# A change to a kernel

A Trainium2 kernel in Tile for eight cores. Each change is traced through the code before it is run; then its result is given, and at the end why.

## The inputs

From the reference program:

~~~python
D_MODEL = 1024
BATCH = 1
SEQ = 512
DEPTH = 2
N_MEM = 256
HEAD_DIM = 64
ROPE_DIM = HEAD_DIM // 4
ROPE_THETA = 500000.0
RMS_EPS = 1e-6
N_TOK_HEADS = 12
N_MEM_HEADS = 4
MIX_WIDTH = (N_TOK_HEADS + N_MEM_HEADS) * HEAD_DIM
MEM_Q = N_MEM_HEADS * HEAD_DIM
D_FF = ((8 * D_MODEL // 3 + 255) // 256) * 256
Q_BLOCK = 128
DSA_KV_RANK = 128
DSA_NOPE = HEAD_DIM - ROPE_DIM
IDX_HEADS = 8
IDX_DIM = 64
DSA_TOPK_MAX = 256
DSA_COLS = [N_TOK_HEADS * HEAD_DIM, DSA_KV_RANK, ROPE_DIM,
            IDX_HEADS * IDX_DIM, IDX_DIM, IDX_HEADS, MEM_Q]
NSA_GROUPS = 2
NSA_HPG = N_TOK_HEADS // NSA_GROUPS
CMP_LEN = 32
CMP_STRIDE = 16
CMP_HIDDEN = 128
SLC_LEN = 64
SLC_TOP_MAX = 16
WIN = 512
NSA_Q_BLOCK = 64
FORCE_SCORE = 1e9
NSA_KV = NSA_GROUPS * HEAD_DIM
NSA_COLS = [N_TOK_HEADS * HEAD_DIM, NSA_KV, NSA_KV, NSA_KV, NSA_KV, NSA_KV, NSA_KV,
            N_TOK_HEADS * 3, MEM_Q]
N_A = (DEPTH + 1) // 2
N_B = DEPTH // 2
kernel_name = "hybrid_dsa_nsa_memory_trunk"
def setup_float32(seed: int = 0) -> dict:
    key = jax.random.key(0)
    ks = jax.random.split(key, 24)
    def w(k, shape, fan_in):
        return jax.random.normal(k, shape, jnp.float32) * fan_in ** -0.5
    def gain(k, shape):
        return 1.0 + 0.02 * jax.random.normal(k, shape, jnp.float32)
    return {
        "x": jax.random.normal(ks[0], (BATCH, SEQ, D_MODEL), jnp.float32),
        "mem": jax.random.normal(ks[1], (BATCH, N_MEM, D_MODEL), jnp.float32),
        "attn_norm": gain(ks[2], (DEPTH, D_MODEL)),
        "mem_norm": gain(ks[3], (DEPTH, D_MODEL)),
        "ffn_norm": gain(ks[4], (DEPTH, D_MODEL)),
        "final_norm": gain(ks[5], (D_MODEL,)),
        "dsa_w_in": w(ks[6], (N_A, D_MODEL, sum(DSA_COLS)), D_MODEL),
        "dsa_ckv_norm": gain(ks[7], (N_A, DSA_KV_RANK)),
        "dsa_w_uk": w(ks[8], (N_A, DSA_KV_RANK, DSA_NOPE), DSA_KV_RANK),
        "dsa_w_uv": w(ks[9], (N_A, DSA_KV_RANK, HEAD_DIM), DSA_KV_RANK),
        "nsa_w_in": w(ks[10], (N_B, D_MODEL, sum(NSA_COLS)), D_MODEL),
        "nsa_cmp_pos_k": 0.1 * jax.random.normal(ks[11], (N_B, CMP_LEN, HEAD_DIM), jnp.float32),
        "nsa_cmp_pos_v": 0.1 * jax.random.normal(ks[12], (N_B, CMP_LEN, HEAD_DIM), jnp.float32),
        "nsa_cmp_k_w1": w(ks[13], (N_B, CMP_LEN * HEAD_DIM, CMP_HIDDEN), CMP_LEN * HEAD_DIM),
        "nsa_cmp_k_w2": w(ks[14], (N_B, CMP_HIDDEN, HEAD_DIM), CMP_HIDDEN),
        "nsa_cmp_v_w1": w(ks[15], (N_B, CMP_LEN * HEAD_DIM, CMP_HIDDEN), CMP_LEN * HEAD_DIM),
        "nsa_cmp_v_w2": w(ks[16], (N_B, CMP_HIDDEN, HEAD_DIM), CMP_HIDDEN),
        "mem_w_kv": w(ks[17], (DEPTH, D_MODEL, 2 * MEM_Q), D_MODEL),
        "w_o": w(ks[18], (DEPTH, MIX_WIDTH, D_MODEL), MIX_WIDTH),
        "ffn_w_in": w(ks[19], (DEPTH, D_MODEL, 2 * D_FF), D_MODEL),
        "ffn_w_down": w(ks[20], (DEPTH, D_FF, D_MODEL), D_FF),
    }
def setup_float32(seed=0):
    import zlib
    import numpy as np
    out = dict(_drawn_inputs(seed))
    spreads = {}
    factors = {'attn_norm': 2.761,
     'mem_norm': 8.0,
     'ffn_norm': 2.759,
     'final_norm': 7.303,
     'dsa_ckv_norm': 8.0,
     'nsa_cmp_pos_k': 8.0,
     'nsa_cmp_pos_v': 8.0}
    for name, (base, spread) in spreads.items():
        noise = np.random.default_rng([zlib.crc32(name.encode()), seed]).standard_normal(out[name].shape)
        drawn = base * np.exp(spread * noise) if base else spread * noise
        out[name] = __import__('jax').numpy.asarray(drawn.astype(out[name].dtype))
    for name, factor in factors.items():
        out[name] = (out[name] * factor).astype(out[name].dtype)
    return out
def setup_inputs():
    return {k: jnp.asarray(v).astype(jnp.bfloat16) for k, v in setup_float32(0).items()}
~~~

## The kernel

This version passes the check below. Parts that the changes do not touch are left out, as marked.

~~~python
import math
import numpy as np
import ml_dtypes
from concourse import mybir
import concourse.bass as bass
from concourse.kernels.custom_comms.mesh import tile_mesh_allgather_device, tile_mesh_alltoall_device
F32 = mybir.dt.float32
BF = mybir.dt.bfloat16
H16 = mybir.dt.float16
ACT = mybir.ActivationFunctionType
ALU = mybir.AluOpType
AX = mybir.AxisListType
GROUPS = [list(range(8))]
NEG = -1e30
EPS = 1e-6
def input_shard_spec():
    c = ("core_a", "core_b", "hbm")
    return {
        "mem_w_kv": (None, None, c),
        "ffn_w_down": (None, c, None),
    }
def _tables():
    inv = 500000.0 ** (-np.arange(0, 16, 2, dtype=np.float64) / 16)
    ang = np.arange(512, dtype=np.float64)[:, None] * inv[None, :]
    cos, sin = np.cos(ang), np.sin(ang)
    u = np.arange(64)
    tab = np.zeros((8, 128, 40), np.float32)
    for r in range(8):
        t = 128 * (u // 16) + 16 * r + (u % 16)
        for half in range(2):
# ... lines 31 to 36 left out
            v[:, 33] = t - 256 * half
    return tab
def kernel(tc, ins, outs):
    nc = tc.nc
    V, S, P, T, Y = nc.vector, nc.scalar, nc.gpsimd, nc.tensor, nc.sync
    pid = nc.partition_id()
    eye = np.eye(128, dtype=np.float32)
    d_tab = nc.inline_tensor(_tables(), name="tab")
    d_idf = nc.inline_tensor(eye, name="idf")
    rows = np.arange(768)
    ed = (rows[None, :] // 12 == np.arange(64)[:, None]).astype(ml_dtypes.bfloat16)
    en = (np.arange(384)[None, :] // 6 == np.arange(64)[:, None]).astype(ml_dtypes.bfloat16)
    d_ed = nc.inline_tensor(ed, name="ed")
    d_en = nc.inline_tensor(np.concatenate([en, en], 0), name="en")
    pos_row = np.concatenate([np.arange(512, dtype=np.float32), np.arange(32, dtype=np.float32) * 16 + 31])
    d_pos = nc.inline_tensor(np.tile(pos_row[None], (128, 1)), name="posr")
    with tc.sbuf_pool(name="sb", bufs=1) as sb, tc.sbuf_pool(name="rot", bufs=2) as rot, tc.sbuf_pool(name="rot3", bufs=3) as rot3, \
            tc.psum_pool(name="ps", bufs=2) as ps, tc.psum_pool(name="ps1", bufs=1) as ps1, \
            tc.tile_pool(name="dr", bufs=1, space=bass.MemoryType.DRAM) as dr:
        def ptile(tag, shape, dt=F32):
            return ps.tile(shape, dt, name=tag, tag=tag)
        def po(shape, dt=F32):
            return ps1.tile(shape, dt, name="o", tag="o")
        def px(shape, dt=F32):
            return ps1.tile(shape, dt, name="x", tag="x")
        def pt(shape, dt=F32):
            return ptile("t", shape, dt)
        def pS():
            return ptile("S", [128, 2, 512], F32)
        def sbt(name, shape, dt=F32, tag=None):
            return sb.tile(shape, dt, name=name, tag=tag or name)
        warm = sbt("warm", [1, 2])
        V.memset(warm[:], 0.0)
        S.activation(out=warm[:], in_=warm[:], func=ACT.Exp)
        xt = sbt("xt", [64, 1024], BF)
        idf = sbt("idf", [128, 128])
        gall = sbt("gall", [56, 128], BF)
        w0 = sbt("w0", [128, 8, 1828], BF, "win")
        win = ins["dsa_w_in"][0].rearrange("(k p) c -> p k c", p=128)
        def load_x(q, i):
            q.dma_start(out=xt[16 * i:16 * i + 16, :], in_=ins["x"][0][bass.ds(pid * 16 + 128 * i, 16), :])
        S.dma_start(out=idf[:], in_=d_idf[:])
        load_x(Y, 0)
        S.dma_start(out=gall[0:16, :], in_=ins["attn_norm"].rearrange("a (k p) -> (a k) p", p=128))
        load_x(Y, 1)
        load_x(S, 2)
        load_x(Y, 3)
        for kk in range(4):
            Y.dma_start(out=w0[:, 2 * kk:2 * kk + 2, 768:1496], in_=win[:, 2 * kk:2 * kk + 2, 768:1496])
        tab2 = sbt("tab2", [128, 40])
        S.dma_start(out=tab2[:], in_=d_tab[bass.ds(pid, 1)].rearrange("o u c -> (o u) c"))
        tab = tab2[0:64]
        memt = sbt("memt", [128, 2, 1024], BF, "part")
        Y.dma_start(out=memt[:], in_=ins["mem"][0].rearrange("(a p) d -> p a d", p=128))
        posr2 = sbt("posr2", [128, 544])
        Y.dma_start(out=posr2[:], in_=d_pos[:])
        wukv = sbt("wukv", [128, 112], BF)
        Y.dma_start(out=wukv[:, 0:48], in_=ins["dsa_w_uk"][0])
        Y.dma_start(out=wukv[:, 48:112], in_=ins["dsa_w_uv"][0])
        gck = sbt("gck", [64, 128], BF)
        Y.dma_start(out=gck[:], in_=ins["dsa_ckv_norm"][:, :].to_broadcast([64, 128]))
        Y.dma_start(out=gall[16:32, :], in_=ins["mem_norm"].rearrange("a (k p) -> (a k) p", p=128))
        Y.dma_start(out=gall[32:48, :], in_=ins["ffn_norm"].rearrange("a (k p) -> (a k) p", p=128))
        Y.dma_start(out=gall[48:56, :], in_=ins["final_norm"].rearrange("(k p) -> k p", p=128))
        wm = sbt("wm", [128, 2, 8, 64], BF)
        for l in range(2):
            Y.dma_start(out=wm[:, l], in_=ins["mem_w_kv"][l].rearrange("(k p) c -> p k c", p=128))
        Y.dma_start(out=w0[:, :, 0:768], in_=win[:, :, 0:768])
        Y.dma_start(out=w0[:, :, 1496:1752], in_=win[:, :, 1496:1752])
        edt = sbt("edt", [64, 768], BF)
        Y.dma_start(out=edt[:], in_=d_ed[:])
        ent = sbt("ent", [128, 384], BF)
        Y.dma_start(out=ent[:], in_=d_en[:])
        idb = sbt("idb", [128, 128], BF)
        V.tensor_copy(out=idb[:], in_=idf[:])
        idh = sbt("idh", [128, 128], H16)
        V.tensor_copy(out=idh[:], in_=idf[:])
        mh = sbt("mh", [128, 2])
        P.memset(mh[:], -0.5)
        onesb = sbt("onesb", [128, 1], BF)
        P.memset(onesb[:], 1.0)
        zb = sbt("zb", [128, 128], BF)
        P.memset(zb[:], 0.0)
        onesf = sbt("onesf", [64, 128])
        P.memset(onesf[:], 1.0)
        istk = sbt("istk", [128, 64], H16)
        V.tensor_tensor(out=istk[:], in0=idf[:, 0:64], in1=idf[:, 64:128], op=ALU.add)
        i2 = sbt("i2", [64, 128], H16)
        for half in range(2):
            P.tensor_copy(out=i2[:, 64 * half:64 * half + 64], in_=idf[0:64, 0:64])
        def rsqrt(out, v, n):
            P.tensor_tensor(out=out, in0=v, in1=mh[0:v.shape[0], 0:n], op=ALU.pow)
        cos16 = tab[:, 0:16]
        sin16 = tab[:, 16:32]
        def rope(eng, out, src, H, nm):
            t1 = sbt(nm + "a", [64, H, 16], F32)
            t2 = sbt(nm + "b", [64, H, 16], F32)
            cb = cos16.unsqueeze(1).to_broadcast([64, H, 16])
            s0 = sin16[:, 0:8].unsqueeze(1).to_broadcast([64, H, 8])
            s1 = sin16[:, 8:16].unsqueeze(1).to_broadcast([64, H, 8])
            eng.tensor_tensor(out=t1[:], in0=src[:, :, 0:16], in1=cb, op=ALU.mult)
            eng.tensor_tensor(out=t2[:, :, 0:8], in0=src[:, :, 8:16], in1=s0, op=ALU.mult)
            eng.tensor_tensor(out=t2[:, :, 8:16], in0=src[:, :, 0:8], in1=s1, op=ALU.mult)
            eng.tensor_tensor(out=out[:, :, 0:16], in0=t1[:], in1=t2[:], op=ALU.add)
        xps = pt([128, 8, 64], BF)
        for k in range(8):
            T.transpose(xps[:, k, :], xt[0:64, 128 * k:128 * k + 128], idb[0:64, 0:64])
        gps = pt([128, 16], BF)
        T.transpose(gps[:], gall[0:16, :], idb[0:16, 0:16])
        gT = sbt("gT", [128, 56])
        V.tensor_copy(out=gT[:, 0:16], in_=gps[:])
        def gbc(idx, n):
            return gT[:, idx * 8:idx * 8 + 8].unsqueeze(2).to_broadcast([128, 8, n])
        xgf = sbt("xgf", [128, 8, 64])
        V.tensor_tensor(out=xgf[:], in0=xps[:], in1=gbc(0, 64), op=ALU.mult)
        xhl = sbt("xhl", [128, 8, 128], BF)
        S.copy(out=xhl[:, :, 0:64], in_=xgf[:])
        V.tensor_tensor(out=xhl[:, :, 64:128], in0=xgf[:], in1=xhl[:, :, 0:64], op=ALU.subtract)
        ss0 = sbt("ss0", [64, 1])
        junk = sbt("junk", [128, 1024], BF)
        S.activation(out=junk[0:64, :], in_=xt[:], func=ACT.Square, accum_out=ss0[:])
        V.tensor_scalar(out=ss0[:], in0=ss0[:], scalar1=1.0 / 1024, scalar2=EPS, op0=ALU.mult, op1=ALU.add)
        rsqrt(ss0[:], ss0[:], 1)
        rs0 = ss0
        rs8 = sbt("rs8", [64, 1])
        V.tensor_scalar(out=rs8[:], in0=rs0[0:64, :], scalar1=0.125, scalar2=None, op0=ALU.mult)
        xT = sbt("xT0", [128, 8, 64], F32, "xr0")
        S.copy(out=xT[:], in_=xps[:])
        x16 = sbt("x16", [128, 8, 64], H16)
        V.tensor_copy(out=x16[:], in_=xgf[:])
        def comb(out, pst, n, nm):
            tmp = sbt(nm, [64, n])
            S.copy(out=tmp[:], in_=pst[64:128, 0:n])
            V.tensor_tensor(out=out, in0=pst[0:64, 0:n], in1=tmp[:], op=ALU.add)
        p1 = po([128, 216])
        for k in range(8):
            T.matmul(p1[:, 144:216], lhsT=xhl[:, k, :], rhs=w0[:, k, 1424:1496], start=k == 0, stop=k == 7)
# ... lines 174 to 176 left out
        comb(c1[:], p1[:], 216, "c1t")
        V.tensor_scalar(out=c1[:], in0=c1[:], scalar1=rs0[:], scalar2=None, op0=ALU.mult)
        rope(V, c1[:, 144:208].unsqueeze(1), c1[:, 144:208].unsqueeze(1), 1, "rki")
        ks = sbt("ks", [64, 2, 2, 64], H16)
        kin_ = c1[:, 144:208].unsqueeze(1).to_broadcast([64, 2, 64])
        S.copy(out=ks[:, 0], in_=kin_)
        V.tensor_tensor(out=ks[:, 1], in0=kin_, in1=ks[:, 0], op=ALU.subtract)
        kps = pt([128, 2, 64], H16)
        for a in range(2):
            T.transpose(kps[:, a, :], ks[:, a].rearrange("p a d -> p (a d)"), idh[0:64, 0:64])
        kiT = sbt("kiT", [128, 128], H16)
        V.tensor_copy(out=kiT[:], in_=kps[:].rearrange("p a t -> p (a t)"))
        kiAll = sbt("kiAll", [128, 8, 128], H16)
        tile_mesh_allgather_device(tc, kiAll[:], kiT[:], "R p f -> S p R f", replica_groups=GROUPS)
        gps2 = pt([128, 56], BF)
        T.transpose(gps2[:], gall[:], idb[0:56, 0:56])
        S.copy(out=gT[:, 16:56], in_=gps2[:, 16:56])
        ssm = sbt("ssm", [128, 2])
        for a in range(2):
            S.activation(out=junk[:], in_=memt[:, a, :], func=ACT.Square, accum_out=ssm[:, a:a + 1])
        rsm = sbt("rsm", [128, 2])
        P.tensor_scalar(out=rsm[:], in0=ssm[:], scalar1=1.0 / 1024, scalar2=EPS, op0=ALU.mult, op1=ALU.add)
        rsqrt(rsm[:], rsm[:], 2)
        Dm = sbt("Dm", [128, 2, 128], H16)
        for a in range(2):
            S.activation(out=Dm[:, a, :], in_=idf[:], func=ACT.Copy, scale=rsm[:, a:a + 1])
        memT = sbt("memT", [128, 8, 256], H16, "hA0")
        for kk in range(2):
            mp = pS()
            mpv = mp[:].rearrange("p s (k n) -> p (s k) n", n=256)
            for k in range(4):
                for a in range(2):
                    T.matmul(mpv[:, k, 128 * a:128 * a + 128], lhsT=memt[:, a, 128 * (4 * kk + k):128 * (4 * kk + k) + 128], rhs=Dm[:, a, :], start=True, stop=True)
            S.copy(out=memT[:, 4 * kk:4 * kk + 4, :], in_=mpv)
        wmg = sbt("wmg", [128, 8, 2, 64], H16)
        for l in range(2):
            P.tensor_tensor(out=wmg[:, :, l], in0=wm[:, l], in1=gbc(2 + l, 64), op=ALU.mult)
        sg = sbt("sg", [64, 8], H16)
        V.tensor_scalar(out=sg[:], in0=c1[:, 208:216], scalar1=0.0, scalar2=2.0, op0=ALU.is_ge, op1=ALU.mult)
        V.tensor_scalar(out=sg[:], in0=sg[:], scalar1=-1.0, scalar2=None, op0=ALU.add)
        wabs = sbt("wabs", [64, 8])
        V.scalar_tensor_tensor(out=wabs[:], in0=c1[:, 208:216], scalar=8 ** -0.5 * 64 ** -0.5, in1=sg[:], op0=ALU.mult, op1=ALU.mult)
        V.tensor_scalar(out=wabs[:], in0=wabs[:], scalar1=rs0[:], scalar2=None, op0=ALU.mult)
        p2 = px([128, 512])
        for k in range(8):
            T.matmul(p2[:], lhsT=xhl[:, k, :], rhs=w0[:, k, 912:1424], start=k == 0, stop=k == 7)
        qi = sbt("qi", [64, 8, 64])
        comb(qi[:].rearrange("p h d -> p (h d)"), p2[:], 512, "qit")
        rope(V, qi[:], qi[:], 8, "rqi")
        V.tensor_tensor(out=qi[:], in0=qi[:], in1=wabs[:].unsqueeze(2).to_broadcast([64, 8, 64]), op=ALU.mult)
        qs = sbt("qs", [64, 8, 2, 64], H16)
        S.copy(out=qs[:, :, 0, :], in_=qi[:])
        V.tensor_tensor(out=qs[:, :, 1, :], in0=qi[:], in1=qs[:, :, 0, :], op=ALU.subtract)
        qps = pt([128, 8, 64], H16)
        for h in range(8):
            T.transpose(qps[:, h, :], qs[:, h].rearrange("p a d -> p (a d)"), idh[0:64, 0:64])
        qiT = sbt("qiT", [128, 512], H16)
        S.copy(out=qiT[:], in_=qps[:].rearrange("p h d -> p (h d)"))
        wps = pt([128, 8])
        T.matmul(wps[:], lhsT=i2[:], rhs=sg[:], start=True, stop=True)
        wsel = sbt("wsel", [128, 4])
        for half in range(2):
            b = 64 * half
            V.tensor_copy(out=wsel[b:b + 64, :], in_=wps[b:b + 64, :].rearrange("p (a b) -> p a b", b=2)[:, :, half])
        Wd = sbt("Wd", [128, 4, 64], H16)
        V.tensor_tensor(out=Wd[:], in0=istk[:].unsqueeze(1).to_broadcast([128, 4, 64]), in1=wsel[:].unsqueeze(2).to_broadcast([128, 4, 64]), op=ALU.mult)
        ss2 = sbt("ss2", [64, 1])
        S.activation(out=junk[0:64, 0:128], in_=c1[:, 0:128], func=ACT.Square, accum_out=ss2[:])
        rs2 = sbt("rs2", [64, 1])
        V.tensor_scalar(out=rs2[:], in0=ss2[:], scalar1=1.0 / 128, scalar2=EPS, op0=ALU.mult, op1=ALU.add)
        rsqrt(rs2[:], rs2[:], 1)
        ckn = sbt("ckn", [64, 128], H16)
        V.scalar_tensor_tensor(out=ckn[:], in0=c1[:, 0:128], scalar=rs2[:], in1=gck[:], op0=ALU.mult, op1=ALU.mult)
        cps = pt([128, 64], H16)
        T.transpose(cps[:], ckn[:], idh[0:64, 0:64])
        ckT = sbt("ckT", [128, 64], H16)
        S.copy(out=ckT[:], in_=cps[:])
        kvp = po([64, 112])
        T.matmul(kvp[:], lhsT=ckT[:], rhs=wukv[:], start=True, stop=True)
        kv16 = sbt("kv16", [64, 128], H16)
        V.tensor_copy(out=kv16[:, 16:128], in_=kvp[:])
        rope(V, kv16[:, 0:64].unsqueeze(1), c1[:, 128:144].unsqueeze(1), 1, "rkr")
        kvt = pt([128, 64], H16)
        T.transpose(kvt[:], kv16[:], idh[0:64, 0:64])
        pay = sbt("pay", [128, 64], H16)
        S.copy(out=pay[:], in_=kvt[:])
        kvAll = sbt("kvAll", [128, 8, 64], H16)
        tile_mesh_allgather_device(tc, kvAll[:], pay[:], "R p f -> S p R f", replica_groups=GROUPS)
        mq = px([128, 256])
        for k in range(8):
            T.matmul(mq[:], lhsT=wmg[:, k].rearrange("p l c -> p (l c)"), rhs=memT[:, k, :], start=k == 0, stop=k == 7)
        kvm = sbt("kvm", [128, 256], H16)
        S.copy(out=kvm[:], in_=mq[:])
        kvmA = sbt("kvmA", [128, 8, 256], H16)
        tile_mesh_allgather_device(tc, kvmA[:], kvm[:], "R p f -> S p R f", replica_groups=GROUPS)
        cb = sbt("cb", [64, 512])
        V.tensor_scalar(out=cb[:], in0=posr2[0:64, 0:512], scalar1=tab[:, 32:33], scalar2=NEG, op0=ALU.is_gt, op1=ALU.mult)
        cb2 = sbt("cb2", [128, 256])
        V.tensor_scalar(out=cb2[:], in0=posr2[:, 0:256], scalar1=tab2[:, 33:34], scalar2=NEG, op0=ALU.is_gt, op1=ALU.mult)
        kin1 = kiAll[:, :, 0:64].rearrange("d r (i p) -> d i r p", i=4)
        kin2 = kiAll[:, :, 64:128].rearrange("d r (i p) -> d i r p", i=4)
        R = []
        lps = [pS(), pS()]
        for hp in range(4):
            lp = lps[hp // 2][:, hp % 2, :]
            T.matmul(lp, lhsT=qiT[:, 128 * hp:128 * hp + 128], rhs=kin1, start=True, stop=False)
            T.matmul(lp, lhsT=qiT[:, 128 * hp:128 * hp + 128], rhs=kin2, start=False, stop=True)
            r = rot3.tile([128, 2, 512], H16, name="R%d" % hp, tag="npT" if hp % 2 else "npp")
            S.activation(out=r[:, 0], in_=lp, func=ACT.Relu)
            V.scalar_tensor_tensor(out=r[:, 1], in0=lp, scalar=0.0, in1=r[:, 0], op0=ALU.max, op1=ALU.subtract)
            R.append(r)
        hps = [po([128, 256]), px([128, 256])]
        for half in range(2):
            b = 64 * half
            for hp in range(4):
                for a in range(2):
                    T.matmul(hps[half][b:b + 64, :], lhsT=Wd[:, hp, :], rhs=R[hp][:, a, 256 * half:256 * half + 256], start=hp + a == 0, stop=hp + a == 4)
        sc2 = sbt("sc2", [128, 256])
        for half in range(2):
            b = 64 * half
            V.tensor_tensor(out=sc2[b:b + 64, :], in0=hps[half][b:b + 64, :], in1=cb2[b:b + 64, :], op=ALU.add)
        sps = pt([64, 512])
        for hp in range(4):
# ... lines 300 to 302 left out
        S.copy(out=sp1[:], in_=sps[:])
        sc = cb
        P.tensor_tensor(out=sc[:], in0=sp1[:], in1=cb[:], op=ALU.add)
# ... lines 306 to 317 left out
        q16 = sbt("q16", [64, 1024], H16, "q16")
        S.activation(out=q16[:, 0:512], in_=p3[0:64, 0, :], func=ACT.Identity, scale=rs8[:])
        S.activation(out=q16[:, 512:1024], in_=p3[0:64, 1, :], func=ACT.Identity, scale=rs8[:])
        qh = q16[:, 0:768].rearrange("p (h d) -> p h d", d=64)
        rope(P, qh, qh, 12, "rq")
# ... lines 323 to 325 left out
        qT = sbt("qT", [64, 64, 12], H16)
        S.copy(out=qT[:], in_=qtp[:].rearrange("d h t -> d t h"))
        qTf = qT[:].rearrange("d t h -> d (t h)")
        def mem_values(l):
            vm = sbt("vm%d" % l, [128, 2, 4, 64], H16)
            vp = pt([128, 2, 4, 64], H16)
            for c in range(2):
                for h in range(4):
                    T.transpose(vp[:, c, h, :], kvmA[64 * l:64 * l + 64, 4 + h, 128 * c:128 * c + 128], idh[64 * l:64 * l + 64, 64 * l:64 * l + 64])
            S.copy(out=vm[:], in_=vp[:])
            return vm
        def stage_a(tile):
            subs, n, nr = tile["subs"], len(tile["subs"]), tile["rows"]
            sp = pS()
            tile["scores"](sp)
            mn = rot3.tile([128, 2, 2], F32, name="amn")
            for m, (off, nk) in enumerate(subs):
                if nk == 128 * tile["same"] and m:
                    continue
                if tile["same"]:
                    V.tensor_reduce(out=mn[0:nr, :, 0:n], in_=sp[0:nr, :, 0:n * nk].rearrange("p s (m k) -> p s m k", m=n), axis=AX.X, op=ALU.max, negate=True)
                else:
                    V.tensor_reduce(out=mn[0:nr, :, m], in_=sp[0:nr, :, off:off + nk], axis=AX.X, op=ALU.max, negate=True)
            pp = rot3.tile([128, 2, 512], H16, name="npp", tag="npp")
            ls = rot3.tile([128, 2, 2], F32, name="als")
            for s in range(2):
                for m, (off, nk) in enumerate(subs):
                    S.activation(out=pp[0:nr, s, off:off + nk], in_=sp[0:nr, s, off:off + nk], func=ACT.Exp, bias=mn[0:nr, s, m:m + 1], accum_out=ls[0:nr, s, m:m + 1])
            rl = rot3.tile([128, 2, 2], F32, name="arl")
            V.reciprocal(out=rl[0:nr, :, 0:n], in_=ls[0:nr, :, 0:n])
            if tile.get("gate") is not None:
                V.tensor_tensor(out=rl[0:nr, :, 0:n], in0=rl[0:nr, :, 0:n], in1=tile["gate"], op=ALU.mult)
            D = rot3.tile([128, 2, 2, 128], H16, name="nD", tag="nD")
            for s in range(2):
                for m in range(n):
                    if s:
                        S.activation(out=D[0:nr, s, m, 0:nr], in_=idh[0:nr, 0:nr], func=ACT.Copy, scale=rl[0:nr, s, m:m + 1])
                    else:
                        V.tensor_scalar(out=D[0:nr, s, m, 0:nr], in0=idh[0:nr, 0:nr], scalar1=rl[0:nr, s, m:m + 1], scalar2=None, op0=ALU.mult)
            tile["pp"], tile["D"] = pp, D
        def stage_b(tile):
            pp, D, nr = tile["pp"], tile["D"], tile["rows"]
            pT = rot3.tile([128, 2, 4, 128], H16, name="npT", tag="npT")
            for s in range(2):
                tp = pt([128, 4, 128])
                nb = 0
                for m, (off, nk) in enumerate(tile["subs"]):
                    for b in range(nk // 128):
                        T.matmul(tp[:, nb, 0:nr], lhsT=pp[0:nr, s, off + 128 * b:off + 128 * b + 128], rhs=D[0:nr, s, m, 0:nr], start=True, stop=True)
                        nb += 1
                (S.copy if s else V.tensor_copy)(out=pT[:, s, 0:nb, 0:nr], in_=tp[:, 0:nb, 0:nr])
            tile["pv"](pT)
            if "done" in tile:
                tile["done"]()
        def pipeline(tiles):
            prev = None
            for tile in tiles:
                if "before" in tile:
                    tile["before"]()
                stage_a(tile)
                if prev is not None:
                    stage_b(prev)
                prev = tile
            stage_b(prev)
        def mem_tile(l, qmv, oT, vm):
# ... lines 391 to 394 left out
            qm = sbt("qm%d" % l, [128, 4, 64], H16)
            S.copy(out=qm[b0:b0 + 64], in_=mt[b0:b0 + 64])
            def scores(sp):
                for h in range(4):
                    c = 64 * (h % 2)
                    T.matmul(sp[c:c + 64, h // 2, 0:256], lhsT=qm[b0:b0 + 64, h, :], rhs=kvmA[b0:b0 + 64, h, :], start=True, stop=True)
            def pv(pT):
                op = pt([128, 2, 128])
                for pr in range(2):
                    for c in range(2):
                        T.matmul(op[:, pr, :], lhsT=vm[:, c, 2 * pr:2 * pr + 2, :].rearrange("p a d -> p (a d)"), rhs=pT[:, pr, c, :], start=c == 0, stop=c == 1)
                for half in range(2):
                    b = 64 * half
                    S.copy(out=oT[b:b + 64, 6:8, :], in_=op[b:b + 64, :, b:b + 64])
            return {"subs": ((0, 256),), "same": 2, "rows": 128, "scores": scores, "pv": pv}
        oT0 = sbt("oT0", [128, 8, 64], H16)
        vm0 = mem_values(0)
        mt0 = mem_tile(0, q16[:, 768:1024], oT0, vm0)
        vm1 = mem_values(1)
        def gate(dst, src):
            P.tensor_copy(out=dst, in_=src)
# ... lines 416 to 418 left out
        def load_wo(l, after):
            w = sbt("wo%d" % l, [128, 8, 1024], BF, "wo")
            gate(w[0:1, 0, 0:1], after)
            Y.dma_start(out=w[:], in_=ins["w_o"][l].rearrange("(k p) c -> p k c", p=128))
            wo.append(w)
# ... lines 424 to 439 left out
        load_ffn(0, kvmA[0:1, 0, 0:1])
        wn = sbt("wn", [128, 8, 1828], BF, "win")
        wv = ins["nsa_w_in"][0].rearrange("(k p) c -> p k c", p=128)
        w1 = sbt("w1", [128, 2, 16, 128], BF)
        w2 = sbt("w2", [128, 2, 64], BF)
        pe = sbt("pe", [32, 2, 64], BF)
        gate(wn[0:1, 0, 768:769], kvmA[0:1, 0, 0:1])
        Y.dma_start(out=wn[:, :, 768:1572], in_=wv[:, :, 768:1572])
        for kv, nm in enumerate(("k", "v")):
            Y.dma_start(out=w2[:, kv, :], in_=ins["nsa_cmp_%s_w2" % nm][0])
            Y.dma_start(out=pe[:, kv, :], in_=ins["nsa_cmp_pos_%s" % nm][0])
        def load_w1(after):
            for kv in range(2):
                gate(w1[0:1, kv, 0, 0:1], after)
            for kv, nm in enumerate(("k", "v")):
                Y.dma_start(out=w1[:, kv], in_=ins["nsa_cmp_%s_w1" % nm][0].rearrange("(q p) h -> p q h", p=128))
        def load_wn(after):
            for c in (0, 1572):
                gate(wn[0:1, 0, c:c + 1], after)
            Y.dma_start(out=wn[:, :, 0:768], in_=wv[:, :, 0:768])
            Y.dma_start(out=wn[:, :, 1572:1828], in_=wv[:, :, 1572:1828])
        HS = (slice(0, 32), slice(32, 64))
        def rstd(sq, n, nm):
            sp = px([64, 1])
            for k in range(8):
                T.matmul(sp[0:n, :], lhsT=sq[:, k, :], rhs=onesb[:], start=k == 0, stop=k == 7)
            rs = sbt(nm + "rs", [64, 1])
            V.tensor_scalar(out=rs[0:n, :], in0=sp[0:n, :], scalar1=1.0 / 1024, scalar2=EPS, op0=ALU.mult, op1=ALU.add)
            rsqrt(rs[0:n, :], rs[0:n, :], 1)
            return rs
        def gained(out, xT, gi):
            V.tensor_tensor(out=out, in0=xT, in1=gbc(gi, 32), op=ALU.mult)
        def warmup(src, rhs, n):
            wp = pt([64, 512])
            m = src.shape[-1]
            for _ in range(n):
                T.matmul(wp[0:m, :], lhsT=src, rhs=rhs, start=True, stop=True)
        def mix(l, h, oT, xin):
            pp = px([128, 8, 32])
            for m in range(8):
                for kk in range(8):
                    T.matmul(pp[:, m, :], lhsT=wo[l][:, kk, 128 * m:128 * m + 128], rhs=oT[:, kk, HS[h]], start=kk == 0, stop=kk == 7)
            nm = "f%d%d" % (l, h)
            xa = sbt(nm + "xa", [128, 8, 32], F32, "xa%d" % h)
            V.tensor_tensor(out=xa[:], in0=xin, in1=pp[:], op=ALU.add)
            sq = sbt(nm + "sq", [128, 8, 32], BF, "nsq%d" % h)
            S.activation(out=sq[:], in_=xa[:], func=ACT.Square)
            xg = sbt(nm + "xg", [128, 8, 32], F32, "nxg%d" % h)
            gained(xg[:], xa[:], 4 + l)
            rs = rstd(sq, 32, nm)
            dg = sbt(nm + "dg", [32, 32], F32, "fdg%d" % h)
            V.tensor_scalar(out=dg[:], in0=idf[0:32, 0:32], scalar1=rs[0:32, :], scalar2=None, op0=ALU.mult)
            bps = px([128, 32])
            T.matmul(bps[:], lhsT=onesf[0:32, :], rhs=dg[:], start=True, stop=True)
            hT = sbt(nm + "h", [128, 8, 32], BF, "fh%d" % h)
            V.tensor_tensor(out=hT[:], in0=xg[:], in1=bps[:].unsqueeze(1).to_broadcast([128, 8, 32]), op=ALU.mult)
            hA = sbt("hA%d%d" % (l, h), [128, 8, 8, 32], BF, "hA%d" % h)
            tile_mesh_allgather_device(tc, hA[:].rearrange("p r k t -> p r (k t)"), hT[:].rearrange("p k t -> p (k t)"), "R p f -> S p R f", replica_groups=GROUPS)
            return xa, hA
        def ffn_send(l, h, hA):
            a = sbt("a%d%d" % (l, h), [128, 3, 256], BF, "ffa%d" % h)
            for c in range(3):
                n = 128 if c < 2 else 96
                gp = pS()
                for gu in range(2):
                    for k in range(8):
                        T.matmul(gp[0:n, gu, 0:256], lhsT=wg[l][:, gu, k, 128 * c:128 * c + n], rhs=hA[:, :, k, :], start=k == 0, stop=k == 7)
                th = rot.tile([128, 256], F32, name="fth")
                S.activation(out=th[0:n, :], in_=gp[0:n, 0, 0:256], func=ACT.Tanh, scale=0.5)
                s1 = rot.tile([128, 256], F32, name="fs1")
                V.scalar_tensor_tensor(out=s1[0:n, :], in0=th[0:n, :], scalar=1.0, in1=gp[0:n, 0, 0:256], op0=ALU.add, op1=ALU.mult)
                V.scalar_tensor_tensor(out=a[0:n, c, :], in0=s1[0:n, :], scalar=0.5, in1=gp[0:n, 1, 0:256], op0=ALU.mult, op1=ALU.mult)
            part = sbt("part%d%d" % (l, h), [128, 8, 8, 32], BF, ("part", "part2")[h])
            for mm in range(4):
                dp = (px if mm % 2 else po)([128, 2, 256])
                for q in range(2):
                    m = 2 * mm + q
                    for c in range(3):
                        n = 128 if c < 2 else 96
                        T.matmul(dp[:, q, :], lhsT=wd[l][0:n, c, 128 * m:128 * m + 128], rhs=a[0:n, c, :], start=c == 0, stop=c == 2)
                src = dp[:].rearrange("p q (s u) -> p s q u", u=32)
                (S.copy if mm % 2 else V.tensor_copy)(out=part[:, :, 2 * mm:2 * mm + 2, :], in_=src)
            rcv = sbt("rcv%d%d" % (l, h), [128, 8, 256], BF, ("rcv", "rcv2")[h])
            tile_mesh_alltoall_device(tc, rcv[:], part[:].rearrange("p s m u -> p s (m u)"), replica_groups=GROUPS)
            return part, rcv
        def ffn_recv(l, h, xa, part, rcv):
            if h and not l:
                warmup(part[:, 0, 0, :], wd[l][:, 0, 0:512], 12)
            yp = pt([128, 8, 32])
            for r in range(8):
                T.matmul(yp[:].rearrange("p k t -> p (k t)"), lhsT=idb[:], rhs=rcv[:, r, :], start=r == 0, stop=r == 7)
            xb = sbt("xb%d%d" % (l, h), [128, 8, 32], F32, "xb%d" % h)
            V.tensor_tensor(out=xb[:], in0=xa[:], in1=yp[:], op=ALU.add)
            return xb
        Vd = sbt("Vd", [128, 4, 2, 64], H16)
        vN = sbt("vN", [128, 4, 8, 16], H16)
        P.tensor_copy(out=vN[64:128], in_=kvAll[64:128].rearrange("d r (i p) -> d i r p", i=4))
        vp = pt([128, 4, 64], H16)
        for i in range(4):
            T.transpose(vp[:, i], vN[64:128, i].rearrange("d r p -> d (r p)"), idh[64:128, 64:128])
        S.copy(out=Vd[:], in_=vp[:].unsqueeze(2).to_broadcast([128, 4, 2, 64]))
        kn = kvAll[0:64].rearrange("d r (i p) -> d i r p", i=4)
        OO = []
        mc0 = sbt("mc0", [64, 128], BF)
        V.tensor_scalar(out=mc0[:], in0=posr2[0:64, 0:128], scalar1=tab[:, 32:33], scalar2=NEG, op0=ALU.is_gt, op1=ALU.mult)
        st = [None, None]
        def dsa_tile(iis):
            subs = []
            off = 0
            for i in iis:
                subs.append((off, 128 * i + 128))
                off += 128 * i + 128
            def scores(sp):
                for s in range(2):
                    for i, (o, nk) in zip(iis, subs):
                        cols = slice(192 * i + 96 * s, 192 * i + 96 * s + 96)
                        T.matmul(sp[0:96, s, o:o + nk], lhsT=qTf[:, cols], rhs=kn[:, 0:i + 1], start=True, stop=False)
                        T.matmul(sp[0:96, s, o:o + nk], lhsT=edt[:, cols], rhs=Mb[:, 0:nk] if i else mc0[:], start=False, stop=True)
            def pv(pT):
                if iis[0] % 2 == 0:
                    OO.append(po([128, 2, 2, 96]))
                for s in range(2):
                    n = 0
                    for i in iis:
                        for b in range(i + 1):
                            T.matmul(OO[i // 2][:, i % 2, s, :], lhsT=Vd[:, b].rearrange("p a d -> p (a d)"), rhs=pT[:, s, n, 0:96], start=b == 0, stop=b == i)
                            n += 1
            return {"subs": tuple(subs), "same": iis[0] + 1 if len(iis) == 1 else 0, "rows": 96, "scores": scores, "pv": pv}
        def dsa_half(h):
            Of = OO[h][:].rearrange("p a s n -> p (a s n)")
            for par in range(2):
                b = 64 * par
                src = Of[b:b + 64, :].rearrange("d (t hp q) -> d hp t q", hp=6, q=2)[:, :, :, par]
                (S.copy if par else V.tensor_copy)(out=oT0[b:b + 64, 0:6, HS[h]], in_=src)
            st[h] = mix(0, h, oT0, xT[:, :, HS[h]])
        pipeline([dsa_tile((0,)), mt0])
        mvp = pt([64, 128])
        T.matmul(mvp[:], lhsT=idf[64:128, 64:128], rhs=m8[64:128, :], start=True, stop=True)
        mg = sbt("mg", [64, 128])
        V.tensor_tensor(out=mg[:], in0=mvp[:], in1=m8[0:64, ::-1], op=ALU.max)
        thr = sbt("thr", [64, 1])
        V.tensor_reduce(out=thr[:], in_=mg[:], axis=AX.X, op=ALU.min)
        V.tensor_scalar(out=thr[:], in0=thr[:], scalar1=-1e29, scalar2=None, op0=ALU.max)
        Mb = sbt("Mb", [64, 512], BF)
        V.tensor_scalar(out=Mb[:], in0=sc[:], scalar1=thr[:], scalar2=NEG, op0=ALU.is_lt, op1=ALU.mult)
# ... lines 585 to 590 left out
        for h in range(2):
            pr.append(ffn_send(0, h, st[h][1]))
            if h:
                load_wo(1, pr[1][1][0:1, 0, 0:1])
                load_ffn(1, pr[1][1][0:1, 0, 0:1])
            else:
                load_wn(pr[0][1][0:1, 0, 0:1])
        xb = [ffn_recv(0, h, st[h][0], *pr[h]) for h in range(2)]
        rc = sbt("rc", [128, 2, 8, 10], H16)
        for kv in range(2):
            for half in range(2):
                pp = pt([128, 32], BF)
                T.transpose(pp[64 * half:64 * half + 64, :], pe[:, kv, :], idb[0:32, 0:32])
                for ab in range(2):
                    S.copy(out=rc[64 * half:64 * half + 64, kv, :, 8 + ab],
                           in_=pp[64 * half:64 * half + 64, :].rearrange("d (ab p h) -> d ab p h", ab=2, h=2)[:, ab, :, half])
        mcb = sbt("mcb", [128, 544], BF)
        V.tensor_scalar(out=mcb[:], in0=posr2[:], scalar1=tab2[:, 32:33], scalar2=NEG, op0=ALU.is_gt, op1=ALU.mult)
        hn = sbt("hn", [128, 8, 64], H16)
        sq1 = sbt("sq1", [128, 8, 64], BF)
        for h in range(2):
            gained(hn[:, :, HS[h]], xb[h][:], 1)
            S.activation(out=sq1[:, :, HS[h]], in_=xb[h][:], func=ACT.Square)
        rs1 = rstd(sq1, 64, "n1")
        rsq = sbt("rsq", [64, 1])
        V.tensor_scalar(out=rsq[:], in0=rs1[:], scalar1=0.125, scalar2=None, op0=ALU.mult)
        rsg = sbt("rsg", [64, 1])
        V.tensor_scalar(out=rsg[:], in0=rs1[:], scalar1=0.5, scalar2=None, op0=ALU.mult)
        def proj(dst, lo, n):
            for k in range(8):
                T.matmul(dst, lhsT=hn[:, k, :], rhs=wn[:, k, lo:lo + n], start=k == 0, stop=k == 7)
# ... lines 622 to 624 left out
        cdup = sbt("cdup", [64, 4, 2, 64], H16)
        S.activation(out=cdup[:], in_=kp[0:64, 0, 0:256].rearrange("p (a d) -> p a d", d=64).unsqueeze(2).to_broadcast([64, 4, 2, 64]), func=ACT.Copy, scale=rs1[:])
        nk16 = sbt("nk16", [64, 512], H16)
        V.tensor_scalar(out=nk16[:, 0:256], in0=kp[0:64, 0, 256:512], scalar1=rs1[:], scalar2=None, op0=ALU.mult)
        S.activation(out=nk16[:, 256:512], in_=kp[0:64, 1, 0:256], func=ACT.Copy, scale=rs1[:])
        gsb = sbt("gsb", [64, 36])
        S.activation(out=gsb[:], in_=kp[0:64, 1, 256:292], func=ACT.Tanh, scale=rsg[:])
        ct = pt([128, 2, 2, 64], H16)
        for kv in range(2):
            for g in range(2):
                T.transpose(ct[:, kv, g, :], cdup[:, 2 * kv + g].rearrange("p a d -> p (a d)"), idh[0:64, 0:64])
        for kv in range(2):
            for half in range(2):
                b = 64 * half
                src = ct[b:b + 64, kv].rearrange("d g (i p h) -> d p (g i) h", i=4, h=2)[:, :, :, half]
                (S.copy if half else V.tensor_copy)(out=rc[b:b + 64, kv, :, 0:8], in_=src)
        ap_ = px([128, 2, 2, 10])
        for kv in range(2):
            for ab in range(2):
                for q in range(8):
                    T.matmul(ap_[:, kv, ab, :], lhsT=w1[:, kv, 8 * ab + q, :], rhs=rc[:, kv, q, :], start=q == 0, stop=q == 7)
        AB = sbt("AB", [128, 2, 2, 10])
        V.tensor_copy(out=AB[:], in_=ap_[:])
        ABA = sbt("ABA", [128, 8, 40], F32, "qit")
        tile_mesh_allgather_device(tc, ABA[:], AB[:].rearrange("p a b c -> p (a b c)"), "R p f -> S p R f", replica_groups=GROUPS)
        bia = sbt("bia", [128, 2])
        V.tensor_tensor(out=bia[:], in0=AB[:, :, 0, 8], in1=AB[:, :, 1, 9], op=ALU.add)
        kv4 = nk16[:].rearrange("p (b x h d) -> p b x h d", b=2, x=2, d=64)[:, :, 0]
        t1 = sbt("rk1", [64, 2, 2, 16])
        t2 = sbt("rk2", [64, 2, 2, 16])
        def b4(ap, n):
            return ap.unsqueeze(1).unsqueeze(1).to_broadcast([64, 2, 2, n])
        V.tensor_tensor(out=t1[:], in0=kv4[:, :, :, 0:16], in1=b4(cos16, 16), op=ALU.mult)
        V.tensor_tensor(out=t2[:, :, :, 0:8], in0=kv4[:, :, :, 8:16], in1=b4(sin16[:, 0:8], 8), op=ALU.mult)
        V.tensor_tensor(out=t2[:, :, :, 8:16], in0=kv4[:, :, :, 0:8], in1=b4(sin16[:, 8:16], 8), op=ALU.mult)
        V.tensor_tensor(out=kv4[:, :, :, 0:16], in0=t1[:], in1=t2[:], op=ALU.add)
        kt = pt([128, 4, 64], H16)
        for b in range(4):
            T.transpose(kt[:, b, :], nk16[:, 128 * b:128 * b + 128], idh[0:64, 0:64])
        pay1 = sbt("pay1", [128, 4, 64], H16)
        V.tensor_copy(out=pay1[:], in_=kt[:])
        kvA = sbt("kvA", [128, 8, 256], H16, "rcv")
        tile_mesh_allgather_device(tc, kvA[:], pay1[:].rearrange("p b t -> p (b t)"), "R p f -> S p R f", replica_groups=GROUPS)
        V.tensor_scalar(out=gsb[:], in0=gsb[:], scalar1=0.5, scalar2=0.5, op0=ALU.mult, op1=ALU.add)
        gd = dr.tile([2, 384, 3], F32, name="gd")
        for g in range(2):
# ... lines 671 to 680 left out
        S.activation(out=nq[:, 768:1024], in_=qp[0:64, 1, 256:512], func=ACT.Copy, scale=rsq[:])
        S.activation(out=nqv[:, 0], in_=qp[0:64, 0, 0:384].rearrange("p (j d) -> p j d", d=64), func=ACT.Copy, scale=rsq[:])
        S.activation(out=nqv[:, 1, 0:2], in_=qp[0:64, 0, 384:512].rearrange("p (j d) -> p j d", d=64), func=ACT.Copy, scale=rsq[:])
        S.activation(out=nqv[:, 1, 2:6], in_=qp[0:64, 1, 0:256].rearrange("p (j d) -> p j d", d=64), func=ACT.Copy, scale=rsq[:])
# ... lines 685 to 687 left out
        V.tensor_copy(out=nqr[:], in_=nq[:, 0:768])
        rope(V, nqr[:].rearrange("p (h d) -> p h d", d=64), nq[:, 0:768].rearrange("p (h d) -> p h d", d=64), 12, "rnq")
        qTn = []
        for nm, src in (("qTr", nqr), ("qTc", nq)):
# ... lines 692 to 711 left out
        OG = []
        def nsa_score(dst, g, i, br):
            b0 = 64 * g
            cols = slice(96 * i, 96 * i + 96)
            T.matmul(dst, lhsT=qTr[b0:b0 + 64, cols], rhs=kvn[b0:b0 + 64, 2 * br, 0:i + 1], start=True, stop=False)
            T.matmul(dst[:, 128 * i:128 * i + 128], lhsT=ent[b0:b0 + 64, cols], rhs=mcb[b0:b0 + 64, 128 * i:128 * i + 128], start=False, stop=True)
        def nsa_pv(pT, s, n, g, i, br):
            for b in range(i + 1):
                T.matmul(OG[i // 2][:, g, i % 2, :], lhsT=Vn[:, br, b, g].rearrange("p a d -> p (a d)"), rhs=pT[:, s, n + b, 0:96], start=br + b == 0, stop=br == 1 and b == i)
        def nsa_pair(i):
            nk = 128 * i + 128
            def scores(sp):
                for g in range(2):
                    for br in range(2):
                        nsa_score(sp[0:96, g, nk * br:nk * br + nk], g, i, br)
            def pv(pT):
                if i == 0:
                    OG.append(po([128, 2, 2, 96]))
                for g in range(2):
                    for br in range(2):
                        nsa_pv(pT, g, br * (i + 1), g, i, br)
            return {"subs": ((0, nk), (nk, nk)), "same": i + 1, "rows": 96, "scores": scores, "pv": pv, "gate": grow[:, :, i, 1:3]}
        def nsa_tile(g, i):
            nk = 128 * i + 128
            def scores(sp):
                for br in range(2):
                    nsa_score(sp[0:96, br, 0:nk], g, i, br)
            def pv(pT):
                if g == 0 and i == 2:
                    OG.append(po([128, 2, 2, 96]))
                for br in range(2):
                    nsa_pv(pT, br, 0, g, i, br)
            return {"subs": ((0, nk),), "same": i + 1, "rows": 96, "scores": scores, "pv": pv, "gate": grow[:, g, i, 1:3].unsqueeze(2)}
# ... lines 745 to 755 left out
        V.tensor_tensor(out=gx[:], in0=pf, in1=pf, op=ALU.mult)
        V.tensor_scalar(out=gx[:], in0=gx[:], scalar1=0.044715, scalar2=1.0, op0=ALU.mult, op1=ALU.add)
        V.tensor_tensor(out=gx[:], in0=gx[:], in1=pf, op=ALU.mult)
        S.activation(out=gx[:], in_=gx[:], func=ACT.Tanh, scale=math.sqrt(2 / math.pi))
        gy = sbt("gy", [128, 2, 2, 31], H16)
        V.scalar_tensor_tensor(out=gy[:].rearrange("p a g c -> p (a g c)"), in0=gx[:], scalar=1.0, in1=pf, op0=ALU.add, op1=ALU.mult)
# ... lines 762 to 795 left out
        def cmp_T(ph):
            tcp = pt([31, 8, 96], H16)
            for a in range(8):
                T.transpose(tcp[:, a, :], ph[:, a, :], idh[0:96, 0:96])
            S.copy(out=pcT[:].rearrange("p g i n -> p (g i) n"), in_=tcp[:])
        st1 = [None, None]
        oS = sbt("oS", [128, 1, 6, 64], F32, "xhl")
        def nsa_evac(h):
            for par in range(2):
                b = 64 * par
                for g in range(2):
                    src = OG[h][b:b + 64, g].rearrange("d a n -> d (a n)").rearrange("d (t hp q) -> d hp t q", hp=3, q=2)[:, :, :, par]
                    (S.copy if par else V.tensor_copy)(out=oS[b:b + 64, 0, 3 * g:3 * g + 3, HS[h]], in_=src)
        def nsa_half(h):
            oc = px([128, 2, 192])
            for g in range(2):
                T.matmul(oc[:, g], lhsT=vcd[:, g].rearrange("p a d -> p (a d)"),
                         rhs=pcT[:, g, 2 * h:2 * h + 2, :].rearrange("p a n -> p (a n)"), start=True, stop=True)
            for par in range(2):
                b = 64 * par
                for g in range(2):
                    src = oc[b:b + 64, g].rearrange("d (t hp q) -> d hp t q", hp=3, q=2)[:, :, :, par]
                    hs = (slice(b, b + 64), slice(3 * g, 3 * g + 3), HS[h])
                    V.tensor_tensor(out=oT1[hs], in0=oS[hs[0], 0, hs[1], hs[2]], in1=src, op=ALU.add)
            st1[h] = mix(1, h, oT1, xb[h][:])
# ... lines 821 to 826 left out
        def fin():
            nsa_evac(1)
            nsa_half(1)
# ... lines 830 to 851 left out
~~~

## The check

Each version is built for the chip and then run in the instruction-level simulator with its race detector on. The run must end, and the outputs must be finite and agree with the reference within bounds. A version can fail by a data race, a semaphore race, a deadlock, NaN or inf, wrong values, a read of memory that it has not written, or a refusal by the build. The simulator fills memory that was never written with NaN and refuses most reads of bytes that still belong to an earlier tile. Tile gives a tile its slot at its first write; tiles of one tag take their slots in the order in which the code first writes them, while other ready work may be reordered; a deadlock over slots is found when the kernel is built.

## Change 1, to the kernel above

~~~diff
--- before.py
+++ after.py
@@ -111,21 +111,19 @@
         V.tensor_copy(out=idb[:], in_=idf[:])
         idh = sbt("idh", [128, 128], H16)
         V.tensor_copy(out=idh[:], in_=idf[:])
-        mh = sbt("mh", [128, 2])
+        mh = sbt("mh", [128, 1])
         P.memset(mh[:], -0.5)
         onesb = sbt("onesb", [128, 1], BF)
         P.memset(onesb[:], 1.0)
-        zb = sbt("zb", [128, 128], BF)
-        P.memset(zb[:], 0.0)
-        onesf = sbt("onesf", [64, 128])
-        P.memset(onesf[:], 1.0)
+        ones128 = sbt("ones128", [128, 128], BF)
+        P.memset(ones128[:], 1.0)
         istk = sbt("istk", [128, 64], H16)
         V.tensor_tensor(out=istk[:], in0=idf[:, 0:64], in1=idf[:, 64:128], op=ALU.add)
         i2 = sbt("i2", [64, 128], H16)
         for half in range(2):
             P.tensor_copy(out=i2[:, 64 * half:64 * half + 64], in_=idf[0:64, 0:64])
         def rsqrt(out, v, n):
-            P.tensor_tensor(out=out, in0=v, in1=mh[0:v.shape[0], 0:n], op=ALU.pow)
+            P.tensor_tensor(out=out, in0=v, in1=mh[0:v.shape[0], 0:1].to_broadcast([v.shape[0], n]), op=ALU.pow)
         cos16 = tab[:, 0:16]
         sin16 = tab[:, 16:32]
         def rope(eng, out, src, H, nm):
@@ -482,20 +480,31 @@
             nm = "f%d%d" % (l, h)
             xa = sbt(nm + "xa", [128, 8, 32], F32, "xa%d" % h)
             V.tensor_tensor(out=xa[:], in0=xin, in1=pp[:], op=ALU.add)
+            n = 256 + 64 * h
+            hT = sbt(nm + "h", [128, n], BF, "fh%d" % h)
+            gained(hT[:, 0:256].rearrange("p (k t) -> p k t", t=32), xa[:], 4 + l)
+            if h:
+                S.copy(out=hT[:, 256:320].bitcast(F32), in_=rsn[l][:])
+            hA = sbt("hA%d%d" % (l, h), [128, 8, n], BF, "hA%d" % h)
+            tile_mesh_allgather_device(tc, hA[:], hT[:], "R p f -> S p R f", replica_groups=GROUPS)
             sq = sbt(nm + "sq", [128, 8, 32], BF, "nsq%d" % h)
             S.activation(out=sq[:], in_=xa[:], func=ACT.Square)
-            xg = sbt(nm + "xg", [128, 8, 32], F32, "nxg%d" % h)
-            gained(xg[:], xa[:], 4 + l)
-            rs = rstd(sq, 32, nm)
-            dg = sbt(nm + "dg", [32, 32], F32, "fdg%d" % h)
-            V.tensor_scalar(out=dg[:], in0=idf[0:32, 0:32], scalar1=rs[0:32, :], scalar2=None, op0=ALU.mult)
-            bps = px([128, 32])
-            T.matmul(bps[:], lhsT=onesf[0:32, :], rhs=dg[:], start=True, stop=True)
-            hT = sbt(nm + "h", [128, 8, 32], BF, "fh%d" % h)
-            V.tensor_tensor(out=hT[:], in0=xg[:], in1=bps[:].unsqueeze(1).to_broadcast([128, 8, 32]), op=ALU.mult)
-            hA = sbt("hA%d%d" % (l, h), [128, 8, 8, 32], BF, "hA%d" % h)
-            tile_mesh_allgather_device(tc, hA[:].rearrange("p r k t -> p r (k t)"), hT[:].rearrange("p k t -> p (k t)"), "R p f -> S p R f", replica_groups=GROUPS)
-            return xa, hA
+            sp = px([128, 32])
+            for k in range(8):
+                T.matmul(sp[:], lhsT=ones128[:], rhs=sq[:, k, :], start=k == 0, stop=k == 7)
+            rs = sbt(nm + "rs", [128, 32], F32, "frs%d" % h)
+            V.tensor_scalar(out=rs[:], in0=sp[:], scalar1=1.0 / 1024, scalar2=EPS, op0=ALU.mult, op1=ALU.add)
+            rsqrt(rs[:], rs[:], 32)
+            hv = hA[:, :, 0:256].rearrange("p r (k t) -> p r k t", t=32)
+            if h:
+                rsA = sbt("rsA%d" % l, [128, 8, 32], F32, "rsA")
+                tile_mesh_allgather_device(tc, rsA[:], rs[:], "R p f -> S p R f", replica_groups=GROUPS)
+                rsv[l] = [hA[:, :, 256:320].bitcast(F32), rsA[:]]
+            else:
+                rsn[l] = rs
+            return xa, hv
+        rsn = [None, None]
+        rsv = [None, None]
         def ffn_send(l, h, hA):
             a = sbt("a%d%d" % (l, h), [128, 3, 256], BF, "ffa%d" % h)
             for c in range(3):
@@ -504,11 +513,15 @@
                 for gu in range(2):
                     for k in range(8):
                         T.matmul(gp[0:n, gu, 0:256], lhsT=wg[l][:, gu, k, 128 * c:128 * c + n], rhs=hA[:, :, k, :], start=k == 0, stop=k == 7)
-                th = rot.tile([128, 256], F32, name="fth")
-                S.activation(out=th[0:n, :], in_=gp[0:n, 0, 0:256], func=ACT.Tanh, scale=0.5)
-                s1 = rot.tile([128, 256], F32, name="fs1")
-                V.scalar_tensor_tensor(out=s1[0:n, :], in0=th[0:n, :], scalar=1.0, in1=gp[0:n, 0, 0:256], op0=ALU.add, op1=ALU.mult)
-                V.scalar_tensor_tensor(out=a[0:n, c, :], in0=s1[0:n, :], scalar=0.5, in1=gp[0:n, 1, 0:256], op0=ALU.mult, op1=ALU.mult)
+                rb = rsv[l][h][0:n]
+                gr = rot.tile([128, 8, 32], F32, name="fgr")
+                V.tensor_tensor(out=gr[0:n], in0=gp[0:n, 0, 0:256].rearrange("p (r t) -> p r t", t=32), in1=rb, op=ALU.mult)
+                th = rot.tile([128, 8, 32], F32, name="fth")
+                S.activation(out=th[0:n], in_=gr[0:n], func=ACT.Tanh, scale=0.5)
+                ur = sbt("fur%d%d%d" % (l, h, c), [128, 8, 32], F32, "fur")
+                V.tensor_tensor(out=ur[0:n], in0=gp[0:n, 1, 0:256].rearrange("p (r t) -> p r t", t=32), in1=rb, op=ALU.mult)
+                V.scalar_tensor_tensor(out=gr[0:n], in0=th[0:n], scalar=1.0, in1=gr[0:n], op0=ALU.add, op1=ALU.mult)
+                V.scalar_tensor_tensor(out=a[0:n, c, :].rearrange("p (r t) -> p r t", t=32), in0=gr[0:n], scalar=0.5, in1=ur[0:n], op0=ALU.mult, op1=ALU.mult)
             part = sbt("part%d%d" % (l, h), [128, 8, 8, 32], BF, ("part", "part2")[h])
             for mm in range(4):
                 dp = (px if mm % 2 else po)([128, 2, 256])
~~~

### Trace

1. The diff, in order.
- `mh` shrinks from [128, 2] to [128, 1]. `zb` and `onesf` go, and `ones128` [128, 128] BF arrives.
- `rsqrt` takes in1 as `mh[0:rows, 0:1]` broadcast to n columns.
- In `mix`, `hT` becomes [128, n] with n = 256 or 320. It holds ungained-by-rs data, and for h = 1 also 64 bf16 columns of bits from `rsn[l]`. `hA` becomes [128, 8, n], and its gather moves up. `xg`, `dg`, `bps` and the `rstd` call go. `sp` [128, 32] takes PSUM tag "x", `rs` is [128, 32] under "frs0/1", and `rsA` gets a third gather for h = 1.
- `rsn` and `rsv` are Python lists filled by `mix`.
- In `ffn_send`, `gr` (rot), `th` (rot) and `ur` (tag "fur") apply the scale after the matmul. `fs1` goes.

2. The constants. Who writes `mh` before its first read? `P.memset(mh[:], -0.5)` covers its one column. The calls are `rsqrt(ss0, ss0, 1)`, `rsqrt(rsm, rsm, 2)` with [128, 1] broadcast to [128, 2], `rstd` with [0:n, 1], and the new one with n = 32. All operands are SBUF tiles on GpSimd, which is legal there. A step-0 in1 on `P` also appears in the `wmg` product through `gbc`. Reading one element repeatedly stays inside the row.

3. Removed names. `onesf` was read only in the `bps` matmul, which is gone. `zb` has no reader in any printed line; whether one of the omitted lines reads it cannot be seen. `fs1`, `xg` and `dg` have no printed reader left. `rstd` remains for `rs1`.

4. The sum of squares. `T.matmul(sp[:], lhsT=ones128[:], rhs=sq[:, k, :], start=k == 0, stop=k == 7)` has K = 128, M = 128, N = 32. The result sp[p, t] is the sum over q and k of sq[q, k, t], the same for every p, so 1024 terms are summed for each token. At k = 0 the start flag clears the bank's bits, k = 1 to 6 add, and k = 7 ends. Thirty-two fp32 columns lie within one bank. `ones128` is memset in full. The scale 1/1024 plus EPS and power -0.5 reproduce the earlier rs, now replicated on partitions.

5. Tag "x" has one slot. Does `sp` wait on something that waits on it? In `mix` the order is `pp`, the V add into `xa`, then `sp`. The add is the last reader of `pp`, and `sq` depends on `xa`. The V `tensor_scalar` then reads `sp`, which frees it. The removed order was `pp`, `sp`, `bps`, so one tenant fewer follows. No cycle forms, and Tile's semaphores keep the V read behind matmul k = 7.

6. The payload. For h = 0, `gained(hT[:, 0:256]...)` writes all 256 columns in k, t order. For h = 1, n = 320: columns 0 to 255 by `gained`, then `hT[:, 256:320].bitcast(F32)` gives 64 × 2 = 128 bytes = 32 fp32, from byte 512, a multiple of 4. `rsn[l][:]` is [128, 32] fp32, so the shapes agree. All 320 columns are written before the gather reads `hT[:]`. Is `rsn[l]` set? `mix(l, 0)` sets it in its else branch, and `mix(0, 1)` comes from `dsa_half(1)`. `nsa_half(1)` is in `fin`, and the call of `nsa_half(0)` is in omitted lines.

7. The received view. Each rank's row in `hA` is 320 × 2 = 640 bytes; rank 7 starts at 4480 and its fp32 part at 4992, divisible by 4. `hA[:, :, 256:320].bitcast(F32)` is [128, 8, 32] with row step 160 fp32. A gather moves bits without dtype change, so bf16 patterns that look odd are not computed on. `hv[:, :, k, :]` is [128, 8, 32], rank then token, 256 columns, the order that the old `hA[:, :, k, :]` had.

8. Which rs meets which half? `rsv[l] = [hA[:, :, 256:320]..., rsA]`. Entry 0 is carried by the half-1 gather and holds each rank's half-0 rs; entry 1 is the half-1 rs from `rsA`. In `ffn_send(l, 0)` the matmul reads hA0 and `rb` comes from hA1; for h = 1 `rb` is rsA. Index [h] selects correctly, and rank and token order match the matmul columns.

9. Is `rsv[l]` filled before `ffn_send(l, 0)`? For l = 0 the loop `for h in range(2): pr.append(ffn_send(0, h, st[h][1]))` contains no `mix`, yet trip h = 1 needs `st[1]`, so `mix(0, 1)` was traced before trip 0. For l = 1 the calls stand in omitted lines; only `nsa_half(1)` inside `fin` is printed, ahead of the omitted tail. That remains unseen.

10. The gating arithmetic. gr = g·rs from PSUM with `rb` in SBUF, one PSUM input per VectorE instruction, within the limit of the Trainium skill's PSUM page. th = tanh(0.5·gr); gr becomes (th + 1)·gr; a = 0.5·gr·ur with ur = u·rs. That is silu(g·rs)·(u·rs), which equals the old result because the scale is constant over the contraction. In-place `gr` has identical in and out patterns, so no shifted overlap arises. Chunk c = 2 uses n = 96 in `rb`, `gr`, `th`, `ur` and `a`, and the consumers read `a[0:n]` with the same n.

11. Rotation. `fgr` has two slots: c = 0, 1, 2 use slots 0, 1, 0, the third after c = 0's last multiply. `fur` has one slot: c = 1's write waits for c = 0's final multiply, an earlier V instruction that depends only on `th` from ScalarE. `th` reads only `gr` of its own chunk, and its slot, one of two, is when reused freed by an earlier chunk's V multiply. No cycle closes. All reads of gp stay within the two-slot "S" tag and its dependencies.

12. Reuse across layers. `hA1` of layer 0 is held until the last `rb` read of `ffn_send(0, 0)` and its own matmuls; layer 1 writes it after layer 0's sends and receives. `rsA` and `frs0` follow the same course. `frs0`'s reader is the S.copy of the same layer's h = 1, so the layer-1 tenant comes later. The third gather depends on `rs` and on no later instruction.

13. Precision and space. `hT` is rounded to bf16 before rather than after the row scale; relative rounding is alike and PSUM holds fp32. New bytes: hA1 1024, rsA 1024, fur 1024, frs 256, fh1 128. Removed: nxg 2048, fdg 256, onesf 512; `fgr` replaces `fs1` at equal size, and `ones128` replaces `zb`. The net is near 0.6 KiB, small growth.

14. Weighing. No printed step yields a fault. The riskiest new access is the bitcast read of half-0 scales out of the half-1 gather; it closes on `S.copy(out=hT[:, 256:320].bitcast(F32), in_=rsn[l][:])` and on the order of step 9. Left open are the omitted layer-1 calls and any hidden reader of `zb`. The forecast is a pass.

Verdict before the run: it passes the check (chance of passing: 80 in 100).

### Result

The version produced NaN or inf.

~~~text
concourse.bass_interp.WorkerFailure: Worker process crashed during simulation: 3 (exit code 1)
Worker 3 raised bass_rust.NonfiniteError: f01h_911 has 128 nan elements, 0.3125%
~~~

## Trying a fix

Worker 3 reports `f01h_911`, the half-1 `hT` of layer 0, with 128 nan elements, 0.3125%. That share makes 40960 elements, exactly 128 × 320 read as bf16. `S.copy(out=hT[:, 256:320].bitcast(F32), in_=rsn[l][:])` puts each finite fp32 scale into two bf16 columns. The low 16 mantissa bits become a bf16 element of their own, and are NaN when they have the form 0x7f81 or 0xff81 and up. `ones128` makes a token's scale equal on all partitions, so one such token likely gives the 128. The declaration of the mixed payload as BF set it off; step 7 took the gather as indifferent to these patterns. The send tile and the received tile, for both layers, need an element type under which the scales and the packed activations are all finite. Fp32 supplies it: a finite bf16 in the high half fixes a finite exponent. Rounding the scales would lose bits.

~~~diff
--- before.py
+++ after.py
@@ -481,10 +481,10 @@
             xa = sbt(nm + "xa", [128, 8, 32], F32, "xa%d" % h)
             V.tensor_tensor(out=xa[:], in0=xin, in1=pp[:], op=ALU.add)
-            n = 256 + 64 * h
-            hT = sbt(nm + "h", [128, n], BF, "fh%d" % h)
-            gained(hT[:, 0:256].rearrange("p (k t) -> p k t", t=32), xa[:], 4 + l)
+            n = 128 + 32 * h
+            hT = sbt(nm + "h", [128, n], F32, "fh%d" % h)
+            gained(hT[:, 0:128].bitcast(BF).rearrange("p (k t) -> p k t", t=32), xa[:], 4 + l)
             if h:
-                S.copy(out=hT[:, 256:320].bitcast(F32), in_=rsn[l][:])
-            hA = sbt("hA%d%d" % (l, h), [128, 8, n], BF, "hA%d" % h)
+                S.copy(out=hT[:, 128:160], in_=rsn[l][:])
+            hA = sbt("hA%d%d" % (l, h), [128, 8, n], F32, "hA%d" % h)
             tile_mesh_allgather_device(tc, hA[:], hT[:], "R p f -> S p R f", replica_groups=GROUPS)
             sq = sbt(nm + "sq", [128, 8, 32], BF, "nsq%d" % h)
@@ -496,9 +496,9 @@
             V.tensor_scalar(out=rs[:], in0=sp[:], scalar1=1.0 / 1024, scalar2=EPS, op0=ALU.mult, op1=ALU.add)
             rsqrt(rs[:], rs[:], 32)
-            hv = hA[:, :, 0:256].rearrange("p r (k t) -> p r k t", t=32)
+            hv = hA[:, :, 0:128].bitcast(BF).rearrange("p r (k t) -> p r k t", t=32)
             if h:
                 rsA = sbt("rsA%d" % l, [128, 8, 32], F32, "rsA")
                 tile_mesh_allgather_device(tc, rsA[:], rs[:], "R p f -> S p R f", replica_groups=GROUPS)
-                rsv[l] = [hA[:, :, 256:320].bitcast(F32), rsA[:]]
+                rsv[l] = [hA[:, :, 128:160], rsA[:]]
             else:
                 rsn[l] = rs
~~~

The gather now reads 128 or 160 fp32 words per partition, all finite; the matmuls see only activation bytes through a bf16 view, and the scales are read as plain fp32. Byte counts, offsets and tags stay as they were, so space and slots do not change. The new risk is the narrowing bitcast of a slice, whose outer step must double. Layer 1 and the collectives after the stop have not been seen to run. A pass is likelier than not. Chance of passing: 84 in 100.

The patched version passed the check.

The run confirms that the payload passes once declared `F32`; the patched version was not run on a chip. It does not show which access tripped the check, nor test send and receive tiles apart. The same bytes are written, moved and read at the same offsets, so the patch only quiets the check. It gives up no overlap and no part of the change, and no printed line outside this payload packs words this way.

## Why change 1 failed

The finiteness check judged the elements of `hT` as `BF`, the type under which the tile is declared and under which the gather reads it, although the bits are only stored and moved. Before the change `hT` held only products rounded to `BF` on the write, and the scales stayed in fp32 tiles, in `rs`, `dg` and `bps`, so no half of an fp32 word was an element of its own.

On a chip only the checker objects: the gather moves bf16 to bf16 without a cast, and the same bytes are read back as fp32 (not run).

The trace in hindsight. Step 7 met the exact place and closed it wrongly: "A gather moves bits without dtype change, so bf16 patterns that look odd are not computed on." It assumed that only arithmetic exposes a value to the finiteness check.

Step 6 checked 64 × 2 = 128 bytes and the alignment, but never asked what the low half-words look like as bf16. With `rs` known only after a power of -0.5, its low 16 bits are effectively free. Eight cores times 32 tokens give 256 words in layer 0, each with 254 NaN patterns among the 65536 of its low half, so about one NaN word was to be expected. Layer 1 repeats the gamble. The patched version ends it, since an fp32 element there is either a whole scale or a pair of finite bf16 values.

Step 14 named the bitcast read of these words out of the gather as the riskiest access, not the bf16 view of them in `hT`, and closed it on the write's presence and order, which do not concern bit patterns. The sum of the tiles listed in step 13 (3456 − 2816 = 640 bytes) adds up, but the list leaves out the four small [64, 1] tiles that `rstd` no longer makes for `mix`. Step 2's list of `rsqrt` calls leaves out `rsqrt(rs2[:], rs2[:], 1)`, which is as harmless as the others.

To carry over. When fp32 words are packed by `bitcast` into a bf16 tile, check the low half-words as bf16 values: a checker that takes the elements as bf16 can report a NaN even though the bits are only stored or moved.
